# A change to a kernel

A Trainium2 kernel in raw Bass. Each change is traced through the code before it is run; then its result is given, and at the end why.

## The inputs

From the reference program:

~~~python
D_MODEL = 1024
BATCH = 1
SEQ = 256
DEPTH = 2
N_MIXERS = 2
N_CONV_LAYERS = (DEPTH + 1) // 2
N_ATTN_LAYERS = DEPTH // 2
D_FF = 2816
CONV_WIDTH = 3
HEAD_DIM = 64
N_HEADS = D_MODEL // HEAD_DIM
DILATION_GROUPS = ((128, 1), (512, 4), (2048, 16))
N_GROUPS = len(DILATION_GROUPS)
BLOCK = 128
N_BUCKETS = 32
MAX_EXACT = N_BUCKETS // 2
MAX_DISTANCE = 2048
RMS_EPS = 1e-6
NEG_INF = -1e30
DEPTH_2 = 1
RET_HEADS = 4
RET_DK = 128
RET_DV = D_MODEL // RET_HEADS
GDN_HEADS = 4
GDN_DK = 128
GDN_DV = D_MODEL // GDN_HEADS
CHUNK = 64
CONV_K = 4
N_GROUPS_2 = 4
EXPERTS_PER_GROUP = 4
TOP_K = 2
D_FF_EXPERT = 512
ROPE_BASE = 10000.0
NORM_EPS = 1e-6
L2_EPS = 1e-6
N_MOD = 6
RET_QK = RET_HEADS * RET_DK
RET_V = RET_HEADS * RET_DV
GDN_QK = GDN_HEADS * GDN_DK
GDN_V = GDN_HEADS * GDN_DV
IN_WIDTHS = (RET_QK, RET_QK, RET_V, RET_V, GDN_QK, GDN_QK, GDN_V, GDN_V, GDN_HEADS, GDN_HEADS, D_MODEL, D_MODEL)
D_IN = sum(IN_WIDTHS)
F32 = jnp.float32
_drawn_inputs = setup_inputs
def setup_inputs(seed=0):
    out = dict(first_inputs(seed))
    for name, value in second_inputs(seed + 1).items():
        if name != "x":
            out[name + "_2"] = value
    return out
def setup_inputs(seed=0):
    import zlib
    import numpy as np
    out = dict(_drawn_inputs(seed))
    spreads = {}
    factors = {'attn_q_gain': 7.848,
     'attn_k_gain': 7.566,
     'mod_b_2': 4.138,
     'norm_mix_w_2': 8.0,
     'gdn_a_log_2': 4.455,
     'gdn_dt_bias_2': 3.543,
     'gdn_norm_w_2': 8.0,
     'norm_ffn_w_2': 8.0,
     'b_group_2': 8.0,
     'b_router_2': 33.427}
    for name, (base, spread) in spreads.items():
        noise = np.random.default_rng([zlib.crc32(name.encode()), seed]).standard_normal(out[name].shape)
        drawn = base * np.exp(spread * noise) if base else spread * noise
        out[name] = jnp.asarray(drawn.astype(out[name].dtype))
    for name, factor in factors.items():
        out[name] = (out[name] * factor).astype(out[name].dtype)
    return out
~~~

## The kernel

This version passes the check below. Parts that the changes do not touch are left out, as marked.

~~~python
from contextlib import ExitStack
import numpy as np
import concourse.bass as bass
from concourse import mybir
F32 = mybir.dt.float32
F32R = mybir.dt.float32r
U32 = mybir.dt.uint32
ALU = mybir.AluOpType
ACT = mybir.ActivationFunctionType
AX_X = mybir.AxisListType.X
P = 128
T = 256
TT = T // P
D = 1024
KT = D // P
# ... lines 16 to 22 left out
HEADS, DH = 16, 64
ATT_G = 3
DILATION = ((128, 1), (512, 4), (2048, 16))
BUCKETS = 32
RH, DK, DV = 4, 128, 256
# ... lines 28 to 32 left out
RAW = 6
SPLIT = 4
# ... lines 35 to 37 left out
U0 = {}
# ... lines 39 to 42 left out
    U0[_name] = _at
    _at += _n
COL = {}
_at = 0
for _name, _n in (("ffn1", 16), ("mix", 16), ("ffn2", 16), ("conv", 24), ("nmix2", 8), ("nffn2", 8), ("c", 8),
                  ("qgain", 3), ("kgain", 3)):
    COL[_name] = _at
    _at += _n
ROWS_A = _at
for _name, _n in (("modb", 48), ("taps", 64)):
    COL[_name] = _at
# ... lines 54 to 59 left out
          ("gz0", GZ), ("gz1", GZ + 512), ("gb0", GATE_B), ("gb1", GATE_B + 512),
          ("rg0", RG), ("rg1", RG + 512), ("ga0", GATE_A), ("ga1", GATE_A + 512))
# ... lines 62 to 68 stand in the diff
        ORDER = {
            "start_pool": (("eps_set", 1), ("ones_set", 1), ("zero_set", 1), ("gd_pad", 2), ("gx_zeroed", 2), ("back_ready", 2)),
# ... lines 71 to 78 left out
                           ("gd_off1", 2), ("gd_u_copy1", 2), ("ret_dec0", 4), ("ret_dec1", 4), ("gd_vnew", 2), ("ret_rstd0", 1),
                           ("ret_y0", 4), ("go_rstd0", 1), ("go_y0", 4), ("ret_rstd1", 1), ("ret_y1", 4), ("go_rstd1", 1), ("go_y1", 4)),
            "mix_tensor": (("gab_T", 1), ("gab_mm", 1), ("gd_turned", 2), ("gd_gc", 1), ("gd_gb", 2), ("gd_qk_turned", 1), ("gd_vt0", 1), ("gd_kk", 2), ("gd_qk", 2),
                           ("gd_vt1", 1), ("gd_at", 2), ("ret_turned", 2), ("gd_w", 1), ("ret_score0", 2), ("gd_u", 2), ("ret_score1", 2),
                           ("gd_s", 1), ("gd_out0", 1), ("ret_out0", 1), ("gd_ws", 1), ("gd_out1", 1), ("ret_out1", 1)),
            "landed_a": (("bias_tile0", 128), ("gathered0", 64)),
            "landed_b": (("bias_tile1", 128), ("gathered1", 64)),
            "landed_c": (("wab_in", 16), ("gathered2", 64)),
            "landed_d": (("mirror_in", 16), ("gathered3", 48)),
            "landed_e": (("bias_in", 48), ("table_put", 64)),
            "landed_f": (("x_loaded0", 16), ("table_first", 16)),
            "landed_g": (("x_loaded1", 16), ("table_rest", 96)),
# ... lines 91 to 102 left out
        def S(name):
            name = COUNTER.get(name, name)
            if name not in sems:
                sems[name] = ctx.enter_context(nc.semaphore(name))
            return sems[name]
        def sb(name, shape, dt=F32, scope=ctx):
            return scope.enter_context(nc.sbuf_tensor(name, shape, dt))
# ... lines 110 to 118 left out
        xT_hi, xT_lo = xT[:, :, 0, :], xT[:, :, 1, :]
# ... lines 120 to 126 left out
        ps = ctx.enter_context(nc.psum_tensor("ps", [P, 8, 512], F32))
# ... lines 128 to 132 left out
        bias_vec = nc.dram_tensor("bias_by_distance", (ATT_G * HEADS, DIST), F32, kind="Internal")
# ... lines 134 to 159 left out
        with ExitStack() as sc:
            qT = sb("qT", [P, ATT_G, KT, T], F32, sc)
            kT = sb("kT", [P, ATT_G, KT, T], F32, sc)
            vt = sb("vt", [P, ATT_G, TT, D], F32, sc)
            with ExitStack() as s2:
                qnorm1 = sb("qnorm1", [P, TT, 512], F32, s2)
                hss = sb("hss", [P, TT * 8], F32, s2)
# ... lines 167 to 175 stand in the diff
                arec = sb("arec", [P, TT, HEADS], F32, s2)
        part = [w16[:, i * 1024:i * 1024 + 1024].rearrange("p (t n) -> p t n", t=TT) for i in range(4)]
        stage, sqr, qnorm = part[0:2], part[2], [part[3], qnorm1]
# ... lines 179 to 234 left out
                xtok = sb("xtok", [P, TT, D], F32, s2)
# ... lines 236 to 260 left out
            before = sb("before", [P, TT, EXPERTS], F32, sc)
# ... lines 262 to 272 left out
        ident = sb("ident", [P, P])
        ones = sb("ones", [P, P])
        mirror = sb("mirror", [P, P])
# ... lines 276 to 287 left out
        def load_unit(sp, u, halves):
            if u >= RAW:
                sp.wait_ge(S("pair_used"), u - RAW + 1)
            for dst, src in halves:
                sp.dma_start(dst, src).then_inc(S(f"raw_loaded{u % RAW}"), 16)
        def load_first_unit(sp, halves):
            for half, sem in zip(halves, ("first_loaded", "raw_loaded0")):
# ... lines 295 to 305 left out
        def round_unit(act, u):
# ... lines 307 to 311 left out
            nc.scalar.activation(hi[u % SPLIT][:, :], raw[u % RAW][:, :], ACT.Copy).then_inc(S("hi_ready"), 1)
# ... lines 313 to 319 left out
        def round_first_unit(act, half):
            act.wait_ge(S("raw_loaded0" if half else "first_loaded"), 32)
            nc.scalar.activation(hi[0][:, HALF[half]], raw[0][:, HALF[half]], ACT.Copy).then_inc(S("hi_ready" if half else "first_hi"), 1)
            done.add(("a", 0))
        def split_first_unit(dve, half):
            dve.wait_ge(S("hi_ready" if half else "first_hi"), 1 + (0 if half else AT["first_hi"]))
            nc.vector.tensor_tensor(lo[0][:, HALF[half]], raw[0][:, HALF[half]], hi[0][:, HALF[half]].bitcast(F32),
                                    ALU.subtract).then_inc(S("lo_ready" if half else "first_lo"), 1)
# ... lines 328 to 332 left out
        def warm(n, bank):
            for _ in range(n):
                nc.tensor.matmul(ps[:, bank, 0:P], ones[:, :], ones[:, :], start=True, stop=True, skip_group_check=True)
        def product(dst, w_hi, w_lo, x_hi, x_lo, start, stop):
            nc.tensor.matmul(dst, w_hi, x_hi, start=start, stop=False, skip_group_check=True)
            nc.tensor.matmul(dst, w_hi, x_lo, start=False, stop=False, skip_group_check=True)
            return nc.tensor.matmul(dst, w_lo, x_hi, start=False, stop=stop, skip_group_check=True)
        def unit_parts(u):
            return hi[u % SPLIT][:, :], lo[u % RAW][:, :]
        def out_products(u, o_hi, o_lo, k0, first, last, order):
            w_hi, w_lo = (x.rearrange("p (k n) -> p k n", k=2) for x in unit_parts(u))
            for k, t in order:
                for n in range(2):
                    ts, ns = slice(t * P, t * P + P), slice(n * 512, n * 512 + 512)
# ... lines 347 to 353 left out
        def out_pair(pe, u, parts, turn_first):
            for i, (o_hi, o_lo, k0, ready) in enumerate(parts):
                ready()
# ... lines 357 to 360 left out
            out_products(u, o_hi, o_lo, k0, False, False, [(0, 1), (1, 1)]).then_inc(S("pair_used"), 1)
            o_hi, o_lo, k0, _ = parts[1]
# ... lines 363 to 375 stand in the diff
            for t in range(TT):
                last = tok_products(u, half, banks[t], t)
            last.then_inc(S("pair_used"), 1)
        def early_units(pe, u, n, turn_second, wait_half=None, bank_free=lambda: None, turn_at=(1, 5)):
            for t in range(TT):
                for i in range(2):
# ... lines 382 to 385 left out
                    w_hi, w_lo = (x.rearrange("p (k n) -> p k n", k=KT) for x in unit_parts(u + i))
                    ts = slice(t * P, t * P + P)
# ... lines 388 to 403 left out
        def early_copy_act(act, stage, tmp, t):
            for i in range(2):
                wait_early(act, stage, t, i)
                nc.scalar.activation(tmp[:, t, i, :], ps[:, 2 * t + i, 0:T], ACT.Copy).then_inc(S("early_copy"), 1)
# ... lines 408 to 416 left out
        def feat_unit(pe, u, bank):
            pe_wait_unit(pe, u)
            w_hi, w_lo = (x.rearrange("p (k n) -> p k n", k=KT) for x in unit_parts(u))
# ... lines 420 to 425 left out
        def halves_k(u, src, nk):
            dst = raw[u % RAW][:, :].rearrange("p (k n) -> p k n", k=nk)
            return [(dst[:, 0:nk // 2, :], src[:, 0:nk // 2, :]), (dst[:, nk // 2:nk, :], src[:, nk // 2:nk, :])]
        def root_act(act):
            nc.scalar.activation(root[:, :], eps[:, :], ACT.Sqrt)
        def norm_act(act, n, t):
# ... lines 432 to 437 left out
            nc.scalar.activation(rms[:, t:t + 1], ssq[:, t:t + 1], ACT.Sqrt, bias=eps[:, 0:1], scale=1.0 / D).then_inc(S("norm_rms"), 1)
# ... lines 439 to 465 left out
        def turn_act(act, n, t, scale, shift=None):
            ts, q = slice(t * P, t * P + P), turned_together(n)
            for k in range(KT):
                if k % q == 0:
                    act.wait_ge(S("turned"), TURN_AT["turned", n] + (KT * t + k) // q + 1)
                if n in BY_VALUE:
                    nc.scalar.activation(val[:, k, ts], turn_place(n, t, k), ACT.Identity, scale=scale[:, k:k + 1],
                                         bias=shift[:, k:k + 1]).then_inc(S("turned_val"), 1)
                else:
                    nc.scalar.activation(xT_hi[:, k, ts], turn_place(n, t, k), ACT.Identity, scale=scale[:, k:k + 1],
                                         bias=0.0).then_inc(S("xT_hi_act"), 1)
        def turn_dve(dve, n, t, scale=None):
            ts = slice(t * P, t * P + P)
            if n in BY_VALUE:
                for q in range(2):
                    ks = slice(4 * q, 4 * q + 4)
                    dve.wait_ge(S("turned_val"), TURN_AT["turned_val", n] + 8 * t + 4 * q + 4)
                    nc.vector.tensor_copy(xT_hi[:, ks, ts], val[:, ks, ts]).then_inc(S("xT_hi_ready"), 1)
# ... lines 484 to 508 left out
                turn_dve(dve, n, t, scale)
        def whole_turn_pe(pe, src, ready, counts):
# ... lines 511 to 517 stand in the diff
        def whole_turn_act(act):
            for k in range(KT):
                act.wait_ge(S("turned"), TURN_AT["turned", WHOLE] + 2 * (k // 2) + 2)
                nc.scalar.activation(val[:, k, :], ps[:, k // 2, (k % 2) * T:(k % 2) * T + T], ACT.Copy).then_inc(S("turned_val"), 1)
        def whole_turn_dve(dve):
            for k in range(0, KT, 2):
                dve.wait_ge(S("turned_val"), TURN_AT["turned_val", WHOLE] + k + 2)
                nc.vector.tensor_copy(xT_hi[:, k:k + 2, :], val[:, k:k + 2, :]).then_inc(S("xT_hi_ready"), 1)
                dve.wait_ge(S("xT_hi_ready"), TURN_AT["xT_hi_ready", WHOLE] + k // 2 + 1)
                nc.vector.tensor_tensor(xT_lo[:, k:k + 2, :], val[:, k:k + 2, :], xT_hi[:, k:k + 2, :].bitcast(F32),
# ... lines 528 to 546 left out
        def ffn_sp(sp, f, w_in, w_out, mod_src=None, mod_ring=None, mod_n=0):
# ... lines 548 to 579 left out
        def ffn_act(act, f):
# ... lines 581 to 585 left out
            def first_hi():
                act.wait_ge(S("first_turned"), f.base // N_FFN + 1)
                nc.scalar.activation(m["h_hi"][0][:, :, :].rearrange("p k t -> p (k t)"), ps[:, 5, :], ACT.Copy).then_inc(S("hid_hi"), 1)
            def lo_half(j, ft):
# ... lines 590 to 592 left out
                nc.scalar.activation(m["sum"][ft][:, :, :], ps[:, GU[ft][0]:GU[ft][1] + 1, T:2 * T], ACT.Copy).then_inc(S("gu_part"), 1)
# ... lines 594 to 597 left out
            def hidden_hi(j):
# ... lines 599 to 601 left out
                nc.scalar.activation(m["h_hi"][j % 2][:, :, :].rearrange("p k t -> p (k t)"), m["prod"][j % 2][:, :],
                                     ACT.Copy).then_inc(S("hid_hi"), 1)
# ... lines 604 to 626 left out
        def ffn_dve(dve, f, mod_ring=None, mod_part=None, mod_acc=None, mod_n=0):
            m, last = f.mem, N_FFN - 1
            def modulation(it, b):
                dve.wait_ge(S(f"mod_loaded{b}"), it * 32 + (mod_n * 128 + 32))
                for k in range(4):
                    kk = 4 * b + k
# ... lines 633 to 656 left out
            def gated(j):
# ... lines 658 to 660 left out
                for ft in range(2):
                    ts = slice(ft * T, ft * T + T)
# ... lines 663 to 696 left out
        def ffn_pe(pe, f, n, turn_second, turn_first, wait_half=None, bank_free=lambda: None, last_step=lambda: None):
            m = f.mem
            def gate_up(i, ft):
# ... lines 700 to 705 left out
                w_hi, w_lo = (x.rearrange("p (k g n) -> p k g n", k=KT, g=2) for x in unit_parts(u))
# ... lines 707 to 790 left out
        def gates_act(act):
            act.wait_ge(S("gate_sum"), 1)
            for c in range(4):
                nc.scalar.activation(gate_row[:, :, c * 256:c * 256 + 256], ps[:, ACC[c], :].rearrange("p (v n) -> p v n", v=2),
                                     ACT.Copy).then_inc(S("gate_row"), 1)
# ... lines 796 to 816 left out
        def out_pe(pe, u0, o_hi, o_lo, ready, turn_first, then=lambda m: None):
# ... lines 818 to 822 left out
        CB = [(0, 1, 6), (3, 4, 5), (6, 7, 0), (1, 2, 3)]
# ... lines 824 to 844 left out
        def conv_act(act):
            def copy(i):
# ... lines 847 to 851 left out
                nc.scalar.activation(c_sb[:, :, :].rearrange("p f t -> p (f t)"), ps[:, CB[i][1], :],
                                     ACT.Copy).then_inc(S("conv_c"), 1)
# ... lines 854 to 867 left out
        def conv_dve(dve):
            nc.vector.memset(vpad[:, :, 0:2], 0.0).then_inc(S("conv_pad"), 1)
            dve.wait_ge(S("conv_pad"), 1)
            def mix(i):
                wait_used(dve, U0["conv"] + 3 * i + 2)
                dve.wait_ge(S("conv_c"), i + 1)
                bank = ps[:, CB[i][2], :].rearrange("p (f t) -> p f t", f=2)
                nc.vector.tensor_tensor(vpad[:, :, 2:T + 2], c_sb[:, :, :], bank, ALU.mult).then_inc(S("conv_v"), 1)
# ... lines 876 to 888 left out
                bank = ps[:, CB[i][0], :].rearrange("p (f t) -> p f t", f=2)
                nc.vector.tensor_tensor(yval[:, :, :], cacc[:, :, :], bank, ALU.mult).then_inc(S("conv_y"), 1)
# ... lines 891 to 903 left out
                    mix(3)
            split_ahead(dve, U0["ffn1"])
# ... lines 906 to 921 stand in the diff
            pool.dma_start(relb[:, :], a["rel_bias"]).then_inc(S("bias_in"), 16)
            pool.dma_start(bmask[:, :], a["dist_mask"]).then_inc(S("bias_in"), 16)
            pool.dma_start(mirror[:, :], a["mirror"]).then_inc(S("mirror_in"), 16)
            pool.wait_ge(S("bias_masked"), AT["bias_masked"] + 1)
            pool.dma_start(bias_vec.ap(), bvec[:, :]).then_inc(S("bias_out"), 16)
        def bias_pe(pe):
            pe.wait_ge(S("bias_in"), 48)
            pe.wait_ge(S("cols_copied"), 2)
            nc.tensor.matmul(ps[0:ATT_G * HEADS, 2, 0:DIST], relb[:, :], onehot[:, :], start=True, stop=True).then_inc(S("bias_mm"), 1)
        def bias_dve(dve):
            dve.wait_ge(S("bias_mm"), 1)
            dve.wait_ge(S("bias_in"), 48)
# ... lines 934 to 946 stand in the diff
                pe.wait_ge(S("qk_norm"), q + 1)
# ... lines 948 to 957 stand in the diff
                    wait_xT(pe, n, t, kk)
                    if (t, kk) == (0, 7):
                        turn_second()
                for t in range(TT):
# ... lines 962 to 970 stand in the diff
                if ch >= 2:
                    pe.wait_ge(S("qkv_copy"), 2 * (ch - 1))
# ... lines 973 to 1034 stand in the diff
            whole_turn_pe(pe, att_o, "att_half", (2, 2))
            warm(BRIDGE_TURN, 7)
            out_pe(pe, U0["att_out"], xT_hi, xT_lo, lambda m: wait_whole(pe, 2 * m), turn_first)
        def att_act(act, n):
            def post(ch):
                u = U0["att"] + 2 * ch
                wait_used(act, u + 1)
                g, c = ch // 6, ch % 6
                q = qk_index(ch)
                if is_qk(ch) and q >= 2:
                    act.wait_ge(S("qk_norm"), q - 1)
                for t in range(TT):
                    dst = stage[q % 2][:, t, :] if is_qk(ch) else vt[:, g, t, (c - 4) * 512:(c - 4) * 512 + 512]
                    nc.scalar.activation(dst, ps[:, 2 * (ch % 2) + t, :], ACT.Copy).then_inc(S("qkv_copy"), 1)
                if is_qk(ch):
                    act.wait_ge(S("qkv_copy"), 2 * ch + 2)
                    if q:
                        act.wait_ge(S("qk_ss"), q)
                    nc.scalar.activation(sqr[:, :, :], stage[q % 2][:, :, :], ACT.Square).then_inc(S("qk_sq"), 1)
                    act.wait_ge(S("qk_ss"), q + 1)
                    nc.scalar.activation(hrms[:, :], hss[:, :], ACT.Sqrt, bias=eps[:, 0:1], scale=1.0 / DH).then_inc(S("qk_rms"), 1)
            for ch in range(NCH):
                round_unit(act, U0["att"] + 2 * ch)
# ... lines 1058 to 1064 stand in the diff
                act.wait_ge(S("att_nmax"), s + 1)
# ... lines 1066 to 1082 stand in the diff
        def att_dve(dve, n):
            def norm(ch):
# ... lines 1085 to 1088 left out
                nc.vector.tensor_reduce(hss[:, :], sqr[:, :, :].rearrange("p t (h d) -> p (t h) d", d=DH), AX_X,
# ... lines 1090 to 1093 left out
                if q >= 2:
                    dve.wait_ge(S("qk_turned"), q - 1)
                nc.vector.tensor_tensor(qnorm[q % 2][:, :, :].rearrange("p t (h d) -> p (t h) d", d=DH),
                                        stage[q % 2][:, :, :].rearrange("p t (h d) -> p (t h) d", d=DH),
                                        hrstd[:, :].rearrange("p (h o) -> p h o", o=1).to_broadcast([P, TT * 8, DH]),
                                        ALU.mult).then_inc(S("qk_norm"), 1)
# ... lines 1100 to 1107 stand in the diff
                                            cols[:, gain:gain + 1], None, ALU.mult).then_inc(S("qk_evac"), 1)
            for ch in range(NCH):
                split_unit(dve, U0["att"] + 2 * ch)
                split_unit(dve, U0["att"] + 2 * ch + 1)
                if ch >= 3 and is_qk(ch - 3):
# ... lines 1113 to 1129 stand in the diff
            def half_out(hf):
# ... lines 1131 to 1137 stand in the diff
                    ins = nc.vector.tensor_tensor(att_o[:, t, hf * 512:hf * 512 + 512].rearrange("p (h d) -> p h d", d=DH),
                                                  ps[:, 6 + t, :].rearrange("p (h d) -> p h d", d=DH),
# ... lines 1140 to 1145 stand in the diff
                    split_ahead(dve, U0["att_out"], (AHEAD.index(s - 1),))
                if s + 2 < 2 * HEADS:
                    logits(s + 2)
                if s % 2:
# ... lines 1150 to 1156 stand in the diff
            whole_turn_dve(dve)
            out_dve(dve, U0["att_out"])
# ... lines 1159 to 1214 left out
        def chunk_half(pe, j, pair):
            c, half, u = j // 2, j % 2, mix_u(j)
            if pair == 0:
                pe_wait_unit(pe, u)
            w_hi = hi[u % SPLIT][:, :].rearrange("p (k n) -> p k n", k=4)
            w_lo = lo[u % RAW][:, :].rearrange("p (k n) -> p k n", k=4)
            for t in range(TT):
                if c and half == pair == 0:
                    pe.wait_ge(S("proj_copy"), 2 * (c - 1) + t + 1)
                ts = slice(t * P, t * P + P)
                for k in range(2 * pair, 2 * pair + 2):
                    kk = 4 * half + k
# ... lines 1227 to 1289 left out
        def mix_out_pe(pe, turn_first):
            def ready(m):
                pe.wait_ge(S("mo_lo"), m + 1)
                if m == 0:
                    pe.wait_ge(S("go_y1"), AT["go_y1"] + 4)
# ... lines 1295 to 1348 left out
        def gdn_scores_pe(pe):
            pe.wait_ge(S("gd_qkT"), AT["gd_qkT"] + 4)
            for t in range(TT):
                ts = slice(t * P, t * P + P)
                heads(lambda hd, c: nc.tensor.matmul(ps[:, 4 + t, c], gT[:, 1, hd, ts], gT[:, 1, hd, ts], start=True, stop=True,
                                                     skip_group_check=True)).then_inc(S("gd_kk"), 1)
            for t in range(TT):
                ts = slice(t * P, t * P + P)
                heads(lambda hd, c: nc.tensor.matmul(ps[:, 6 + t, c], gT[:, 0, hd, ts], gT[:, 1, hd, ts], start=True, stop=True,
                                                     skip_group_check=True)).then_inc(S("gd_qk"), 1)
        def gdn_at_pe(pe):
            for t in range(TT):
                pe.wait_ge(S("gd_a"), AT["gd_a"] + 4 * t + 4)
                heads(lambda hd, c: nc.tensor.transpose(ps[:, 4 + t, c], amat[:, t, hd, :], ident[:, :])).then_inc(S("gd_at"), 1)
        def gdn_qk_t_pe(pe):
            pe.wait_ge(S("gd_vtok1"), AT["gd_vtok1"] + 2)
            for t in range(TT):
                pe.wait_ge(S("gd_qkd"), t + 1)
                heads(lambda hd, c: nc.tensor.transpose(ps[:, 2 + t, c], dec[:, t, hd, :], ident[:, :])).then_inc(S("gd_qk_t"), 1)
# ... lines 1368 to 1477 left out
        def mix_proj_act(act):
# ... lines 1479 to 1519 left out
            def post(c):
                kind = CHUNKS[c][0]
                half = int(kind[2]) if len(kind) == 3 else 0
                hs = slice(half * 512, half * 512 + 512)
                gated = {"gb0": 0, "gb1": 1, "rg0": 2, "rg1": 3, "ga0": 4, "ga1": 5}.get(kind)
                if c == 0:
                    act.wait_ge(S("gd_turned"), AT["gd_turned"] + 2)
                for t in range(TT):
                    if t == 0:
                        act.wait_ge(S("proj_t0"), c + 1)
                    else:
                        wait_used(act, mix_u(2 * c + 1))
                    if gated and t == 0:
                        act.wait_ge(S("sig_used"), gated)
                    if gated == 0 and t == 0:
                        act.wait_ge(S("rope_done"), 4)
                    dst = {"rq": rqk[:, 0, t, :], "rk": rqk[:, 1, t, :], "rv": rv[:, t, hs], "rg": sig[:, t, :],
                           "gz": gg[:, t, hs], "ga": sig[:, t, :], "gb": sig[:, t, :]}[kind[:2]]
                    func = {"rg": ACT.Silu, "gz": ACT.Silu, "ga": ACT.Sigmoid, "gb": ACT.Sigmoid}.get(kind[:2], ACT.Copy)
                    nc.scalar.activation(dst, ps[:, t, :], func).then_inc(S("proj_copy"), 1)
# ... lines 1540 to 1965 left out
        H = P // 2
# ... lines 1967 to 2374 left out
            then(nc.vector.scalar_tensor_tensor(R("rest", 4), R("pr", 4), -2.0, R("se", 4), ALU.mult, ALU.add))
# ... lines 2376 to 2379 left out
            then(nc.vector.tensor_tensor(choice[:, :, :], R2("pr", 4), R2("oh2", 4), ALU.add))
# ... lines 2381 to 2511 left out
        def x_of(b, k):
            j, second = HOME[b]
            x, w = x_buffer(j)[:, k, :], WIDTH[b]
            at = second * 2 * H
# ... lines 2516 to 2529 left out
        def router_pe(pe, n, t):
            if t == 0:
                pe.wait_ge(S("rw_lo"), AT["rw_lo"] + 1)
            ts = slice(t * P, t * P + P)
# ... lines 2534 to 2549 left out
        def moe_pe(pe, n0, turn_second):
# ... lines 2551 to 2569 left out
            def gate_up_unit(n, i):
                u = GUU[n][i]
                pe_wait_unit(pe, u)
                w_hi, w_lo = (x.rearrange("p (k g f) -> p k g f", k=2, g=2) for x in unit_parts(u))
# ... lines 2574 to 2576 left out
                for x, b in enumerate(blocks):
                    if i == 0:
                        wait_banks(pe, "g", b)
                    for k in range(2):
                        kk = 2 * i + k
# ... lines 2582 to 2595 left out
            def turn(b):
                pe.wait_ge(S("e_prod"), b + 1)
                if b:
                    pe.wait_ge(S("e_lo"), b)
                w = WIDTH[b]
                for k in range(4):
                    ins = nc.tensor.transpose(ps[:, 6, k * w:k * w + w], prod[b % 2][0:w, k * P:k * P + P], ident[0:w, 0:w])
                ins.then_inc(S("e_turned"), 1)
            def down_unit(n, i):
                u = DNU[n][i]
                pe_wait_unit(pe, u)
                w_hi, w_lo = (x.rearrange("p (k n) -> p k n", k=2) for x in unit_parts(u))
# ... lines 2608 to 2629 left out
            def dense_up(i, b):
                u = GUU[0][i]
                pe_wait_unit(pe, u)
                w_hi, w_lo = (x.rearrange("p (k g f) -> p k g f", k=2, g=2) for x in unit_parts(u))
                for k in range(2):
                    ss, kk = slice(b * P, b * P + P), 2 * i + k
# ... lines 2636 to 2642 left out
            def dense_down(i, t):
                u = DNU[0][i]
                pe_wait_unit(pe, u)
                w_hi, w_lo = (x.rearrange("p (k n) -> p k n", k=2) for x in unit_parts(u))
# ... lines 2647 to 2749 left out
        def gain(name, layer=0):
# ... lines 2751 to 2753 left out
        def _(act):
# ... lines 2755 to 2764 left out
            nc.scalar.activation(cs[:, :], cols[:, COL["c"]:COL["c"] + KT], ACT.Silu).then_inc(S("cs_ready"), 1)
# ... lines 2766 to 2794 left out
        def _(dve):
# ... lines 2796 to 2801 left out
            nc.vector.tensor_scalar(g, g, DH ** -0.5, None, ALU.mult).then_inc(S("cols_ready"), 2)
# ... lines 2803 to 2837 left out
        def _(pe):
# ... lines 2839 to 2841 left out
            nc.tensor.transpose(ps[:, 2, 0:ROWS_A], rows_a[0:ROWS_A, :], ident[0:ROWS_A, 0:ROWS_A]).then_inc(S("tables_turned"), 1)
            nc.tensor.transpose(ps[:, 3, 0:ROWS_B], rows_b[0:ROWS_B, :], ident[0:ROWS_B, 0:ROWS_B]).then_inc(S("tables_turned"), 1)
            def turn(n, t):
                return lambda: turn_pe(pe, n, t)
# ... lines 2846 to 2852 left out
            ffn_pe(pe, F0, 0, turn(0, 1), turn(1, 0), first_half, lambda: pe.wait_ge(S("bias_masked"), AT["bias_masked"] + 1), lambda: mod_cols_pe(pe, 0))
            pe.wait_ge(S("bias_out"), 16)
            pe.wait_ge(S("rows_zeroed"), 80)
            conv_pe(pe, 1, turn(1, 1), turn(2, 0))
            ffn_pe(pe, F1, 2, turn(2, 1), turn(3, 0), last_step=lambda: mod_cols_pe(pe, 1))
            ffn_pe(pe, F2, 3, turn(3, 1), turn(4, 0))
            att_pe(pe, 4, turn(4, 1), turn(6, 0))
            ffn_pe(pe, F3, 6, turn(6, 1), turn(7, 0))
            mix_proj_pe(pe, 7, turn(7, 1))
            mix_out_pe(pe, turn(8, 0))
# ... lines 2863 to 2869 stand in the diff
    for x, d in enumerate(dist):
        if not 0 <= d:
            continue
        b = d if d < exact else min(BUCKETS - 1, exact + int(np.log(d / exact) / np.log(2048 / exact) * (BUCKETS - exact)))
        onehot[b, x] = 1.0
        for g, (window, dil) in enumerate(DILATION):
            if d % dil == 0 and d <= window:
                mask[g * HEADS:(g + 1) * HEADS, x] = 0.0
    half = DK // 2
    inv_freq = (f(1.0) / (f(10000.0) ** (np.arange(half, dtype=f) / f(half)))).astype(f)
    ang = np.arange(T, dtype=f)[:, None] * inv_freq[None, :]
    cossin = np.stack([np.cos(ang), np.sin(ang)]).astype(f).reshape(2, TT, P, half).transpose(2, 0, 1, 3)
# ... lines 2882 to 2898 left out
    out = {
        "onehot": onehot, "dist_mask": mask, "identity": np.eye(P), "mirror": np.eye(P)[::-1], "cossin": cossin, "ret_decay": decay.transpose(1, 0, 2),
        "tri": i <= j, "incl": i >= j, "lev1": lev[0], "levT": np.stack([m.T for m in lev], 1),
        "iota4": np.tile(np.arange(4) + 16, (P, 1)), "strict": i < j, "slot_no": np.tile(np.arange(T), (P, 1)), "moe_cols": moe_cols,
# ... lines 2903 to 2932 left out
~~~

## The check

Each version is built for the chip and then run in the instruction-level simulator with its race detector on. The run must end, and the outputs must be finite and agree with the reference within bounds. A version can fail by a data race, a semaphore race, a deadlock, NaN or inf, wrong values, a read of memory that it has not written, or a refusal by the build. The simulator fills memory that was never written with NaN and refuses most reads of bytes that still belong to an earlier tile. The race detector takes semaphore waits and drains, with what follows from them, as order. Queue order serves between TensorE's matmuls and transposes, except in the row-tile case below; on another engine it does not order a compute instruction's write after an earlier compute instruction's read, whatever the distance. It also counts as data races, when nothing orders them, two engines on one PSUM bank and 32-partition quadrant, reads included; two matmuls from different row tiles of one tiling mode into one bank and quadrant; and two Pool instructions in which different Q7 cores both read or both write the same 16 partitions, the cores being counted from each operand's start partition. A wait on an engine's compute instruction covers its earlier compute instructions. Most reads of SBUF or PSUM bytes last written under another tensor's name are refused, padding included.

## Change 1, to the kernel above

~~~diff
--- before.py
+++ after.py
@@ -62,7 +62,8 @@
 MOD_PAIR = {0: (0, 1), 1: (3, 4), 3: (2, 5)}
 BRIDGE_START, BRIDGE_TURN, BRIDGE_ATT = 12, 6, 12
 LEVELS = 7
-DIST = 384
+DIST = 512
+ODD, EVEN = 0, 256
 def build(nc, a, out):
     with ExitStack() as ctx:
         sems = {}
@@ -167,9 +168,10 @@
                 hrms = sb("hrms", [P, TT * 8], F32, s2)
                 hrstd = sb("hrstd", [P, TT * 8], F32, s2)
             with ExitStack() as s2:
-                bt = [sb(f"bt{i}", [P, ATT_G, T], F32, s2) for i in range(2)]
-                prob = [[sb(f"prob{t}{i}", [P, ATT_G * P * (t + 1)], F32, s2) for i in range(2)] for t in range(TT)]
-                probT = [sb("probT0", [P, ATT_G * P], F32, s2), sb("probT1", [P, ATT_G * T], F32, s2)]
+                probT = [sb(f"probT{t}", [P, 4 * P], F32, s2) for t in range(TT)]
+                sb("probT_end", [P, 64], F32, s2)
+                bt = [sb(f"bt{i}", [P, 5, P], F32, s2) for i in range(2)]
+                prob = [[sb(f"prob{t}{i}", [P, 4 * P], F32, s2) for i in range(2)] for t in range(TT)]
                 amax = sb("amax", [P, 2 * TT], F32, s2)
                 namax = sb("namax", [P, 2 * TT], F32, s2)
                 asum = sb("asum", [P, TT, HEADS], F32, s2)
@@ -363,13 +365,14 @@
             out_products(u + 1, o_hi, o_lo, k0, False, True, [(0, 1)])
             turn_first()
             out_products(u + 1, o_hi, o_lo, k0, False, True, [(1, 1)]).then_inc(S("pair_used"), 1)
-        def tok_products(u, half, bank, t, ready=lambda k: None):
+        def every_second(x, k, t):
+            return x[:, k, :].rearrange("p (i t) -> p t i", t=TT)[:, t, :]
+        def tok_products(u, half, bank, t, ready=lambda k: None, pick=every_second):
             w_hi, w_lo = (x.rearrange("p (k n) -> p k n", k=4) for x in unit_parts(u))
-            ts = slice(t * P, t * P + P)
             for k in range(4):
                 kk = 4 * half + k
                 ready(kk)
-                last = product(ps[:, bank, :], xT_hi[:, kk, ts], xT_lo[:, kk, ts], w_hi[:, k, :], w_lo[:, k, :], kk == 0, kk == KT - 1)
+                last = product(ps[:, bank, :], pick(xT_hi, kk, t), pick(xT_lo, kk, t), w_hi[:, k, :], w_lo[:, k, :], kk == 0, kk == KT - 1)
             return last
         def tok_unit(pe, u, half, banks):
             pe_wait_unit(pe, u)
@@ -511,7 +514,7 @@
             for t in range(TT):
                 pe.wait_ge(S(ready), counts[t])
                 for k in range(KT):
-                    ins = nc.tensor.transpose(ps[:, k // 2, (k % 2) * T + t * P:(k % 2) * T + t * P + P],
+                    ins = nc.tensor.transpose(ps[:, k // 2, (k % 2) * T:(k % 2) * T + T].rearrange("p (i t) -> p t i", t=TT)[:, t, :],
                                               src[:, t, k * P:k * P + P], ident[:, :])
                     if t == TT - 1:
                         ins.then_inc(S("turned"), 1)
@@ -906,16 +909,23 @@
         NCH = 6 * ATT_G
         def is_qk(ch):
             return ch % 6 < 4
-        LOG0, SUM_AT = 2, ATT_G * P
+        SUM_BANK = 1
+        CHUNK_OF = (2, 3, 0, 1, 4, 5)
+        def log_bank(s):
+            return 0 if s % 2 else 2 if s else 4
+        def key_blocks(t):
+            same = [(g, t) for g in range(ATT_G)]
+            return [(0, 0)] + same if t else same + [(0, 1)]
         AHEAD = (10, 20)
         def qk_index(ch):
             return 4 * (ch // 6) + min(ch % 6, 4)
         def att_sp(sp):
             src = a["attn_w_qkv"].rearrange("o (k p) n -> p (o k) n", p=P)
             for ch in range(NCH):
+                at = (6 * (ch // 6) + CHUNK_OF[ch % 6]) * 512
                 for half in range(2):
                     u = U0["att"] + 2 * ch + half
-                    load_unit(sp, u, halves_k(u, src[:, 4 * half:4 * half + 4, ch * 512:ch * 512 + 512], 4))
+                    load_unit(sp, u, halves_k(u, src[:, 4 * half:4 * half + 4, at:at + 512], 4))
             out_sp(sp, U0["att_out"], a["attn_w_out"].rearrange("o k n -> (o k) n"))
         def bias_pool(pool):
             pool.dma_start(onehot[:, :], a["onehot"]).then_inc(S("bias_in"), 16)
@@ -934,13 +944,13 @@
             nc.vector.tensor_tensor(bvec[:, :], ps[0:ATT_G * HEADS, 2, 0:DIST], bmask[:, :], ALU.add).then_inc(S("bias_masked"), 1)
         def att_pool(pool):
             pool.wait_ge(S("bias_out"), 16)
-            pool.wait_ge(S("qk_turned"), 12)
-            pool.wait_ge(S("qk_evac"), 24)
             for hd in range(HEADS):
                 if hd >= 2:
                     pool.wait_ge(S("att_logit"), 2 * (hd - 1))
-                src = bass.AP(bias_vec, hd * DIST, [[1, P], [HEADS * DIST, ATT_G], [1, T]])
-                pool.dma_start(bt[hd % 2][:, :, :], src).then_inc(S(f"bias_tile{hd % 2}"), 16)
+                same = bass.AP(bias_vec, hd * DIST + EVEN, [[1, P], [HEADS * DIST, ATT_G], [1, P]])
+                other = bass.AP(bias_vec, hd * DIST + ODD, [[1, P], [1, TT], [1, P]])
+                pool.dma_start(bt[hd % 2][:, 1:4, :], same).then_inc(S(f"bias_tile{hd % 2}"), 16)
+                pool.dma_start(bt[hd % 2][:, 0:5:4, :], other).then_inc(S(f"bias_tile{hd % 2}"), 16)
         def att_pe(pe, n, turn_second, turn_first):
             def turn(ch):
                 q = qk_index(ch)
@@ -948,10 +958,11 @@
                 if q >= 2:
                     pe.wait_ge(S("qk_evac"), 2 * (q - 1))
                 for pr in range(4):
+                    dst = ps[:, 4 + 2 * (q % 2) + pr // 2, (pr % 2) * T:(pr % 2) * T + T]
                     for t in range(TT):
-                        last = nc.tensor.transpose(ps[:, 4 + 2 * (q % 2) + pr // 2, (pr % 2) * T + t * P:(pr % 2) * T + t * P + P],
-                                                   qnorm[q % 2][:, t, pr * P:pr * P + P],
-                                                   mirror[:, :] if ch % 6 < 2 else ident[:, :])
+                        half = dst.rearrange("p (e t i) -> p t i e", e=2, t=TT)[:, t, :, :] if ch == 0 else dst[:, t * P:t * P + P]
+                        last = nc.tensor.transpose(half, qnorm[q % 2][:, t, pr * P:pr * P + P],
+                                                   ident[:, :] if ch % 6 < 2 else mirror[:, :])
                 last.then_inc(S("qk_turned"), 1)
             def first_chunk():
                 def ready(t, kk):
@@ -962,9 +973,53 @@
                     for half in range(2):
                         if t == 0:
                             pe_wait_unit(pe, U0["att"] + half)
-                        last = tok_products(U0["att"] + half, half, t, t, lambda kk: ready(t, kk))
+                        last = tok_products(U0["att"] + half, half, t, t, lambda kk: ready(t, kk), lambda x, k, t: x[:, k, t * P:t * P + P])
                         if t:
                             last.then_inc(S("pair_used"), 1)
+            PT, O = {0: 5, 1: 3}, {0: 6, 1: 7}
+            def scores(s):
+                hd, t = s // 2, s % 2
+                r, pr = (hd % 2) * DH, hd // 2
+                if s >= 2:
+                    pe.wait_ge(S("att_logit"), s - 1)
+                for c, (g, b) in enumerate(key_blocks(t)):
+                    last = nc.tensor.matmul(ps[:, log_bank(s), c * P:c * P + P], qT[r:r + DH, g, pr, t * P:t * P + P],
+                                            kT[r:r + DH, g, pr, b * P:b * P + P], start=True, stop=True, skip_group_check=True)
+                last.then_inc(S("att_score"), 1)
+            def turn_probs(s):
+                t = s % 2
+                pe.wait_ge(S("att_exp"), s + 1)
+                if s >= 2:
+                    pe.wait_ge(S(f"att_probT{t}"), s // 2)
+                for c in range(4):
+                    last = nc.tensor.transpose(ps[:, PT[t], c * P:c * P + P], prob[t][s // 2 % 2][:, c * P:c * P + P], mirror[:, :])
+                last.then_inc(S("att_turned"), 1)
+            def values(s):
+                hd, t = s // 2, s % 2
+                pe.wait_ge(S(f"att_probT{t}"), hd + 1)
+                if hd == 8 and t == 0:
+                    pe.wait_ge(S("att_half"), 1)
+                for c, (g, b) in enumerate(key_blocks(t)):
+                    last = nc.tensor.matmul(ps[:, O[t], (hd % 8) * DH:(hd % 8) * DH + DH], probT[t][:, c * P:c * P + P],
+                                            vt[:, g, b, hd * DH:hd * DH + DH], start=c == 0, stop=c == 3, skip_group_check=True)
+                last.then_inc(S("att_value"), 1)
+            def sums(hf):
+                pe.wait_ge(S("att_exp"), HEADS if hf == 0 else 2 * HEADS)
+                if hf:
+                    pe.wait_ge(S("att_rec"), 1)
+                for t in range(TT):
+                    last = nc.tensor.matmul(ps[:, SUM_BANK, t * 8:t * 8 + 8], mirror[:, :], asum[:, t, hf * 8:hf * 8 + 8],
+                                            start=True, stop=True, skip_group_check=True)
+                last.then_inc(S("att_sums"), 1)
+            def rest():
+                for s in range(2 * HEADS):
+                    if s + 2 < 2 * HEADS:
+                        scores(s + 2)
+                    if s:
+                        turn_probs(s)
+                        values(s - 1)
+                    if s == HEADS:
+                        sums(0)
             pe.wait_ge(S("mirror_in"), 16)
             first_chunk()
             for ch in range(NCH):
@@ -973,62 +1028,18 @@
                 for half in range(2):
                     if ch:
                         tok_unit(pe, U0["att"] + 2 * ch + half, half, (2 * (ch % 2), 2 * (ch % 2) + 1))
-                if ch >= 2 and is_qk(ch - 2):
+                    if ch == NCH - 1 and half == 0:
+                        turn(ch - 2)
+                        pe.wait_ge(S("qkv_copy"), 2 * NCH - 2)
+                        pe.wait_ge(S("qk_evac"), 22)
+                        scores(0)
+                        scores(1)
+                if 2 <= ch < NCH - 1 and is_qk(ch - 2):
                     turn(ch - 2)
+            pe.wait_ge(S("qk_evac"), 24)
+            turn_probs(0)
             pe.wait_ge(S("qkv_copy"), 2 * NCH)
-            warm(BRIDGE_ATT, 0)
-            pe.wait_ge(S("qk_evac"), 24)
-            LOG, PT, O = {0: LOG0, 1: 0}, {0: 5, 1: 3}, {0: 6, 1: 7}
-            def scores(s):
-                hd, t = s // 2, s % 2
-                r, pr, w = (hd % 2) * DH, hd // 2, P * (t + 1)
-                if s >= 2:
-                    pe.wait_ge(S("att_logit"), s - 1)
-                if s == HEADS + 4:
-                    pe.wait_ge(S("att_rec"), 1)
-                for g in range(ATT_G):
-                    c = g * w
-                    last = nc.tensor.matmul(ps[:, LOG[t] + c // 512, c % 512:c % 512 + w], qT[r:r + DH, g, pr, t * P:t * P + P],
-                                            kT[r:r + DH, g, pr, 0:w], start=True, stop=True, skip_group_check=True)
-                last.then_inc(S("att_score"), 1)
-            def turn_probs(s):
-                t = s % 2
-                pe.wait_ge(S("att_exp"), s + 1)
-                if s >= 2:
-                    pe.wait_ge(S(f"att_probT{t}"), s // 2)
-                for c in range(ATT_G * (t + 1)):
-                    last = nc.tensor.transpose(ps[:, PT[t] + c // 4, (c % 4) * P:(c % 4) * P + P], prob[t][s // 2 % 2][:, c * P:c * P + P], mirror[:, :])
-                last.then_inc(S("att_turned"), 1)
-            def values(s):
-                hd, t = s // 2, s % 2
-                pe.wait_ge(S(f"att_probT{t}"), hd + 1)
-                if hd == 8 and t == 0:
-                    pe.wait_ge(S("att_half"), 1)
-                nb = t + 1
-                for g in range(ATT_G):
-                    for b in range(nb):
-                        c = g * nb + b
-                        last = nc.tensor.matmul(ps[:, O[t], (hd % 8) * DH:(hd % 8) * DH + DH], probT[t][:, c * P:c * P + P],
-                                                vt[:, g, b, hd * DH:hd * DH + DH], start=(c == 0), stop=(c == ATT_G * nb - 1),
-                                                skip_group_check=True)
-                last.then_inc(S("att_value"), 1)
-            def sums(hf):
-                pe.wait_ge(S("att_logit"), HEADS + 3 if hf == 0 else 2 * HEADS)
-                for t in range(TT):
-                    last = nc.tensor.matmul(ps[:, LOG0, SUM_AT + t * 8:SUM_AT + t * 8 + 8], mirror[:, :], asum[:, t, hf * 8:hf * 8 + 8],
-                                            start=True, stop=True, skip_group_check=True)
-                last.then_inc(S("att_sums"), 1)
-            scores(0)
-            scores(1)
-            warm(BRIDGE_ATT, 7)
-            for s in range(2 * HEADS):
-                if s + 2 < 2 * HEADS:
-                    scores(s + 2)
-                turn_probs(s)
-                if s:
-                    values(s - 1)
-                if s == HEADS:
-                    sums(0)
+            rest()
             values(2 * HEADS - 1)
             sums(1)
             warm(BRIDGE_TURN, 3)
@@ -1058,7 +1069,6 @@
                 round_unit(act, U0["att"] + 2 * ch + 1)
                 if ch:
                     post(ch - 1)
-            post(NCH - 1)
             def exp(s):
                 hd, t = s // 2, s % 2
                 x = prob[t][hd % 2][:, :]
@@ -1066,17 +1076,19 @@
                 nc.scalar.activation(x, x, ACT.Exp, bias=namax[:, s % 4:s % 4 + 1],
                                      accum_out=asum[:, t, hd:hd + 1]).then_inc(S("att_exp"), 1)
             exp(0)
+            exp(1)
+            post(NCH - 1)
             for s in range(2 * HEADS):
                 if s in AHEAD:
                     round_ahead(act, U0["att_out"], (AHEAD.index(s),))
                 hd, t = s // 2, s % 2
-                if s + 1 < 2 * HEADS:
+                if 1 <= s and s + 1 < 2 * HEADS:
                     exp(s + 1)
                 if t == 0:
                     act.wait_ge(S("att_turned"), s + 1)
                     if hd:
                         act.wait_ge(S("att_value"), s - 1)
-                    nc.scalar.activation(probT[0][:, :], ps[:, 5, 0:ATT_G * P], ACT.Copy).then_inc(S("att_probT0"), 1)
+                    nc.scalar.activation(probT[0][:, :], ps[:, 5, :], ACT.Copy).then_inc(S("att_probT0"), 1)
             whole_turn_act(act)
             out_act(act, U0["att_out"])
             round_ahead(act, U0["ffn3"])
@@ -1100,8 +1112,8 @@
             def evac(ch):
                 g, c, q = ch // 6, ch % 6, qk_index(ch)
                 dve.wait_ge(S("qk_turned"), q + 1)
-                dst = qT if c < 2 else kT
-                gain = COL["qgain" if c < 2 else "kgain"] + g
+                dst = kT if c < 2 else qT
+                gain = COL["kgain" if c < 2 else "qgain"] + g
                 for half in range(2):
                     k0 = 4 * (c % 2) + 2 * half
                     nc.vector.tensor_scalar(dst[:, g, k0:k0 + 2, :].rearrange("p k t -> p (k t)"), ps[:, 4 + 2 * (q % 2) + half, :],
@@ -1113,17 +1125,14 @@
                     evac(ch - 3)
                 if ch >= 1 and is_qk(ch - 1):
                     norm(ch - 1)
-            evac(NCH - 3)
             def logits(s):
                 hd, t = s // 2, s % 2
-                w = P * (t + 1)
                 dve.wait_ge(S("att_score"), s + 1)
-                dve.wait_ge(S(f"bias_tile{hd % 2}"), 16 * (hd // 2 + 1))
+                dve.wait_ge(S(f"bias_tile{hd % 2}"), 32 * (hd // 2 + 1))
                 if s >= 4:
                     dve.wait_ge(S("att_turned"), s - 3)
-                src = ps[:, 0:2, :].rearrange("p b n -> p (b n)")[:, 0:ATT_G * T] if t else ps[:, 2, 0:ATT_G * P]
-                nc.vector.tensor_tensor_reduce(prob[t][hd % 2][:, :].rearrange("p (g w) -> p g w", g=ATT_G),
-                                               src.rearrange("p (g w) -> p g w", g=ATT_G), bt[hd % 2][:, :, T - w:T],
+                bias = bt[hd % 2][:, :, :].rearrange("p b j -> p (b j)")[:, (1 - t) * P:(5 - t) * P]
+                nc.vector.tensor_tensor_reduce(prob[t][hd % 2][:, :], ps[:, log_bank(s), :], bias,
                                                1.0, -3.0e38, ALU.add, ALU.max, amax[:, s % 4:s % 4 + 1]).then_inc(S("att_logit"), 1)
                 dve.wait_ge(S("att_logit"), s + 1)
                 nc.vector.tensor_scalar(namax[:, s % 4:s % 4 + 1], amax[:, s % 4:s % 4 + 1], -1.0, None, ALU.mult).then_inc(S("att_nmax"), 1)
@@ -1131,7 +1140,7 @@
                 dve.wait_ge(S("att_value"), 16 * (hf + 1))
                 hs = slice(8 * hf, 8 * hf + 8)
                 dve.wait_ge(S("att_sums"), hf + 1)
-                bank = ps[:, LOG0, SUM_AT:SUM_AT + TT * 8].rearrange("p (t h) -> p t h", t=TT)
+                bank = ps[:, SUM_BANK, 0:TT * 8].rearrange("p (t h) -> p t h", t=TT)
                 nc.vector.reciprocal(arec[:, :, hs], bank).then_inc(S("att_rec"), 1)
                 dve.wait_ge(S("att_rec"), hf + 1)
                 for t in range(TT):
@@ -1140,6 +1149,7 @@
                                                   arec[:, t, hs].rearrange("p (h o) -> p h o", o=1).to_broadcast([P, 8, DH]), ALU.mult)
                 ins.then_inc(S("att_half"), 1)
             logits(0)
+            evac(NCH - 3)
             logits(1)
             for s in range(2 * HEADS):
                 if s - 1 in AHEAD:
@@ -1150,7 +1160,7 @@
                     dve.wait_ge(S("att_turned"), s + 1)
                     if s >= 3:
                         dve.wait_ge(S("att_value"), s - 1)
-                    nc.vector.tensor_copy(probT[1][:, :], ps[:, 3:5, :].rearrange("p b n -> p (b n)")[:, 0:ATT_G * T]).then_inc(S("att_probT1"), 1)
+                    nc.vector.tensor_copy(probT[1][:, :], ps[:, 3, :]).then_inc(S("att_probT1"), 1)
                 if s == HEADS:
                     half_out(0)
             half_out(1)
@@ -2863,7 +2873,7 @@
             moe_pe(pe, 8, turn(8, 1))
 def constants():
     f = np.float32
-    dist = 255 - np.arange(DIST)
+    dist = np.concatenate([255 - 2 * np.arange(256), 254 - 2 * np.arange(256)])
     onehot = np.zeros((BUCKETS, DIST), f)
     mask = np.full((ATT_G * HEADS, DIST), NEG, f)
     exact = BUCKETS // 2
~~~

### Trace

1. Hunks in diff order.
- `DIST = 512`, `ODD, EVEN`: width of `onehot`, `bmask`, `bvec`, `bias_vec`, and the bias matmul in bank 2.
- SBUF scope: `probT`, a pad `probT_end`, `bt`, `prob` reordered and resized.
- `tok_products`: stationary operand picked with a step of 2.
- `whole_turn_pe`: stepped output columns in banks 0 to 3.
- Helpers: `SUM_BANK`, `CHUNK_OF`, `log_bank`, `key_blocks`; weight chunks permuted.
- `att_pool`: waits on `qk_turned` and `qk_evac` removed; two DMAs per head on `bias_tile0/1`.
- `turn`, `first_chunk`: chunk 0 in token order, separated by parity at its transpose.
- `att_pe`: `scores(0)`, `scores(1)` moved into the last chunk; banks changed.
- `att_act`: `exp(0)`, `exp(1)` before `post(NCH - 1)`; whole-bank copy.
- `att_dve`: key/query swap, bias wait 32 per head, `evac(NCH - 3)` after `logits(0)`.
- `constants`: distances listed by parity.

2. Is the parity arithmetic right? Tile t holds tokens 2i+t. Queries are turned with `mirror`, so partition p holds i=127-p. A same-parity distance is 2(127-p-j) = 254-2(p+j), which is entry `EVEN`+p+j, at most 256+254=510. Odd query against even key gives 255-2(p+j), entry p+j. Even query against odd key gives 253-2(p+j), entry p+j+1, at most 255. `[1, TT]` supplies offsets 0 and 1 into blocks 0 and 4. For t=1 the slice is blocks 0..3, matching `[(0, 0)] + same`; for t=0 it is blocks 1..4, matching `same + [(0, 1)]`. Dilations 4 and 16 never cross parity, so four blocks suffice. The values are right.

3. Does chunk 0 land like the rest? Source partition 2i+e of tile t goes to column e*128+t*64+i through `"p (e t i) -> p t i e"`, which is token//2 within its parity block. Chunks 0 and 1 are now weight chunks 2 and 3, the keys, turned by `ident`; `evac` sends c<2 to `kT` with `kgain`. The final turn writes column 2i+t, restoring token order. These are fp32 transposes, so the two-slot hazard of narrow transposes does not apply. `onehot` fills exactly one bank, 512 fp32. These places agree.

4. Does the SBUF overlay survive the reorder? The closed first scope held `qnorm1` 4096 bytes and `hss`, `hrms`, `hrstd` 64 each: 4288. `probT` takes 4096 and the pad 256, 4352 in all, so `bt` begins beyond them. `probT[0]` is first written after `att_turned` 1, behind the PE's `turn(15)`, the last `qnorm1` read. The group totals 17664 bytes against 19968 before. With the pool waits gone, `bt` may be written once `bias_out` reaches 16; what older phases keep at those bytes, and what precedes `att_pool` on its queue, is in lines left out. No finding rests on that.

5. Do the moved scores meet occupied banks? Chunk 17 uses banks 2, 3. `turn(15)` has q=11, banks 6, 7. `scores(0)` writes bank 4 after `qk_evac` 22, which covers q=10's banks 4, 5; `qT` group 2 for heads 0..7 is from q=10, so it is present. `scores(1)` writes bank 0 after `qkv_copy` 34, covering chunk 16. `scores(2)` writes bank 2 after `qkv_copy` 36. Later, `scores(3)` waits `att_logit` 2 before reusing bank 0, and `scores(4)` waits 3 for bank 2. Row tiles at partitions 0 and 64 sharing a bank are thus separated. `turn_probs(0)` writes bank 5 after evac 24; `values(0)` uses bank 6 after the same wait. The banks hold.

6. Can the new order stall? DVE has done all splits and `evac(14)` before `logits(0)`; `scores(0)` needs evac 22 only. `turn(15)` needs `qk_norm` 12, given by `norm(15)` at ch=16. Then DVE evacuates 15 and runs `logits(1)`; ACT runs `exp(0)`, `exp(1)`, then `post(17)`, whose products need units already rounded and split. PE waits evac 24, exponent 1, copies 36. At s=1, `turn_probs(1)` needs `att_exp` 2, already issued. At s=16, `sums(0)` waits `att_exp` 16, covering heads 0..7; its bank 1 was freed by chunk 16's copies. At s=31, the final `values(31)` and `sums(1)` follow `att_rec` 1. No cycle appears.

7. Do the buffers rotate safely? `logits(s)` waits `att_turned` s-3, so `prob` and `namax` of s-4 are consumed. Pool reuses `bt[hd%2]` after `att_logit` 2(hd-1), which covers both queries of hd-2. Each bias wait, 32*(hd//2+1), counts both DMAs of the head in full. Within attention the semaphore is sound.

8. Is that semaphore used elsewhere? `S(name)` maps through `COUNTER.get(name, name)`, and `ORDER` prints `"landed_a": (("bias_tile0", 128), ("gathered0", 64))` and `"landed_b": (("bias_tile1", 128), ("gathered1", 64))`. The old total was 8 heads * 16 = 128 on each, matching. Now each parity has 8 heads * 2 DMAs * 16 = 256. The table is untouched by the diff. The reading of the table as bases is shown by uses such as `AT["gd_qkT"] + 4`: a later name starts at the sum of earlier counts.

9. So `gathered0` is based at 128 and its waits lie in 129..192. After attention the shared semaphore already reads 256, since the last `logits` for each parity waits 32*8=256. Every later wait for `gathered0` or `gathered1` therefore passes before its gather has delivered anything. The Trainium skill's DMA page says the full completion count is what shows that the data has landed; here old bias increments supply it. `gathered2` and `gathered3`, on other counters, are unaffected.

10. Could another wait order those gathers? The consumers' lines are left out, but likely they wait for a gather on its own semaphore, and this one is already exceeded. The gather's writes and the compute reads of the gathered rows then have no order. The threshold is exceeded deterministically by increments long since finished, so the wait is met at once rather than by a contest between increments; the visible consequence is an unordered write and read.

11. Weighing: parity values, banks, overlay and order in attention trace clean. The doubled `bias_tile` increments against 128 in the shared counter are certain on every schedule. The forecast is a data race between the expert gathers and their readers, with a semaphore race report or a stale-buffer read as the nearest alternatives. The early `bt` writes remain a lesser, unresolved risk of the same kind.

Verdict before the run: it fails with a data race (chance of passing: 6 in 100).

### Result

The version failed with a data race.

~~~text
RaceCondition: Single-core race (core 0)
WRITE(xtok) without proper synchronization with prior op READ(xtok) which is PE instruction #7962, but this WRITE is only synchronized with PE instructions through #7921. The current op is SDMA packets on SWDGE queue 0 (qPoolDynamic) engines 0,1,2,3,4,5,6,7,8,9,10,11,12,13,14,15 (#66 on engine 0).
Prior Instruction I-15901 :  PE Matmult wait:S[landed_a]>=144 out=[dt.float32@ps_set+3584:[[4096, 128], [1, 128]]] in=[dt.float32@ident_set:[[128, 128], [1, 128]], dt.float32@xtok_set:[[2048, 128], [1, 128]]] start_tensor_calc=True stop_tensor_calc=True is_transpose=True tile_size=(128, 128) tile_position=(0, 0) 
Current Instruction I-1619 :  PL DMACopy out=[dt.float32@xtok_set:[[2048, 128], [1, 1024]]] in=[dt.float32@token_rows_set:[[1024, 256], [1, 1024]], dt.uint32@tab_set:[[60, 128], [1, 1]], R[Pool_val_255_1617]] queue=qPoolDynamic mode=Copy oob_is_err=False cce_op=AluOpType.bypass single_packet=False ant_dge_precooked=False  update:S[landed_a]+=16
~~~

## Trying a fix

Steps 8 and 9 found it. `S[landed_a]>=144` belongs to the prior PE transpose and is 128+16, while the 16 tile DMAs already supply 256. So PE #7962 reads `xtok` before gather #66 writes it, likely its own gather. Both `bias_tile` entries need 256.

~~~diff
--- before.py
+++ after.py
@@ -83,6 +83,6 @@
                            ("gd_vt1", 1), ("gd_at", 2), ("ret_turned", 2), ("gd_w", 1), ("ret_score0", 2), ("gd_u", 2), ("ret_score1", 2),
                            ("gd_s", 1), ("gd_out0", 1), ("ret_out0", 1), ("gd_ws", 1), ("gd_out1", 1), ("ret_out1", 1)),
-            "landed_a": (("bias_tile0", 128), ("gathered0", 64)),
-            "landed_b": (("bias_tile1", 128), ("gathered1", 64)),
+            "landed_a": (("bias_tile0", 256), ("gathered0", 64)),
+            "landed_b": (("bias_tile1", 256), ("gathered1", 64)),
             "landed_c": (("wab_in", 16), ("gathered2", 64)),
             "landed_d": (("mirror_in", 16), ("gathered3", 48)),
~~~

Each parity has eight heads, two DMAs and 16 per DMA, so both bases become 256. The first gather wait on `landed_a` becomes 272, which needs a gather's own 16. The attention waits still run from 32 to 256. The counters now end at 320. A literal 128 in a left-out line, or a later fault that this race hid, remains possible; the attention phase itself raised no report before the gathers, so passing is likely. Chance of passing: 88 in 100.

The patched version passed the check.

The pass confirms that bases of 256 in both entries close the race; not run on a chip. It cures the fault, adds no order beyond each gather's own completion and gives up no part of the change. The `landed_b` entry was not tested alone. That the first gather wait becomes 272, and that the read's wait was meant for that very gather, rest on left-out lines.

## Why change 1 failed

The rule is that a wait for at least a count shows that a DMA has landed only if the count cannot be reached without that DMA's full increment. It comes from the shared counter with bases in `ORDER` and from the Trainium skill's DMA page, where only the full completion count shows landed data. Before the change, one DMA per head matched the table, so a gather wait needed a gather. A chip could be harmed too: the transpose could read rows before the gather lands (not run).

The trace in hindsight. The forecast of a data race was right, and steps 8 and 9 decided it; both hold. Step 4 left the early `bt` writes open for want of printed lines; the patched version keeps them and passes the simulator, which settles that doubt for the check only. Step 3 misnames a tensor: it is the output of the bias matmul, `ps[0:ATT_G * HEADS, 2, 0:DIST]`, that fills one PSUM bank, while `onehot` is its moving operand, written by a DMA and so not in PSUM; the failure does not turn on it.

To carry over. When a change adds or removes increments on a semaphore that several phases share by counted bases, recount the total increments per name and compare it with the base table, because extra increments may meet later waits early and missing ones may leave them unmet.
